# Write-out of the final SSM states at the end of the S5 generator: PSUM packing, evacuation engine and DMA queue

A Trainium2 kernel in Tile, reviewed for correctness before it was run.

## The reference

~~~python
import math
import jax, jax.numpy as jnp
from jax import lax
import numpy as np
D_MODEL = 2048
BATCH = 1
SEQ = 256
DEPTH = 1
DEC_BATCH = 8
DEC_SEQ = 8
PAST_LEN = 2048
PAGE_SIZE = 128
D_SSM = D_MODEL // 2
SSM_GROUP = 16
N_SSM_GROUPS = D_SSM // SSM_GROUP
SSM_STATE = 64
D_CONV = D_MODEL // 2
CONV_WIDTH = 31
D_IN_PROJ = D_SSM + 2 * D_CONV + 2 * D_MODEL
N_EXPERT_GROUPS = 4
EXPERTS_PER_GROUP = 8
N_EXPERTS = N_EXPERT_GROUPS * EXPERTS_PER_GROUP
TOP_K_IN_GROUP = 2
D_EXPERT = D_MODEL // 8
ALPHA = (2 * DEPTH) ** 0.25
BETA = (8 * DEPTH) ** -0.25
LN_EPS = 1e-5
ADA_CHUNKS = 6
kernel_name = "gated_s5_conformer_hmoe_decoder_step"
def _layer_norm(x, g=None, b=None):
    xf = x.astype(jnp.float32)
    mu = jnp.mean(xf, axis=-1, keepdims=True)
    var = jnp.mean(jnp.square(xf - mu), axis=-1, keepdims=True)
    y = (xf - mu) * lax.rsqrt(var + LN_EPS)
    if g is not None:
        y = y * g.astype(jnp.float32) + b.astype(jnp.float32)
    return y.astype(x.dtype)
def _complex_affine_combine(e1, e2):
    ar1, ai1, br1, bi1 = e1
    ar2, ai2, br2, bi2 = e2
    return (ar1 * ar2 - ai1 * ai2,
            ar1 * ai2 + ai1 * ar2,
            ar2 * br1 - ai2 * bi1 + br2,
            ar2 * bi1 + ai2 * br1 + bi2)
def _s5_scan(u, h0_re, h0_im, a_re, a_im, log_dt, b_re, b_im, c_re, c_im, d_skip):
    f32 = jnp.float32
    bsz, seq, _ = u.shape
    uf = u.astype(f32).reshape(bsz, seq, N_SSM_GROUPS, SSM_GROUP)
    a_re = a_re.astype(f32)
    a_im = a_im.astype(f32)
    dt = jnp.exp(log_dt.astype(f32))[:, None]
    mag = jnp.exp(dt * a_re)
    ang = dt * a_im
    ab_re = mag * jnp.cos(ang)
    ab_im = mag * jnp.sin(ang)
    den = jnp.square(a_re) + jnp.square(a_im)
    k_re = ((ab_re - 1.0) * a_re + ab_im * a_im) / den
    k_im = (ab_im * a_re - (ab_re - 1.0) * a_im) / den
    b_re = b_re.astype(f32)
    b_im = b_im.astype(f32)
    bb_re = k_re[..., None] * b_re - k_im[..., None] * b_im
    bb_im = k_re[..., None] * b_im + k_im[..., None] * b_re
    bu_re = jnp.einsum('bsgk,gpk->bsgp', uf, bb_re)
    bu_im = jnp.einsum('bsgk,gpk->bsgp', uf, bb_im)
    h0_re = h0_re.astype(f32)
    h0_im = h0_im.astype(f32)
    bu_re = bu_re.at[:, 0].add(ab_re * h0_re - ab_im * h0_im)
    bu_im = bu_im.at[:, 0].add(ab_re * h0_im + ab_im * h0_re)
    ar = jnp.broadcast_to(ab_re, bu_re.shape)
    ai = jnp.broadcast_to(ab_im, bu_re.shape)
    _, _, s_re, s_im = lax.associative_scan(_complex_affine_combine, (ar, ai, bu_re, bu_im), axis=1)
    y = (jnp.einsum('bsgp,gkp->bsgk', s_re, c_re.astype(f32))
         - jnp.einsum('bsgp,gkp->bsgk', s_im, c_im.astype(f32))
         + d_skip.astype(f32).reshape(N_SSM_GROUPS, SSM_GROUP) * uf)
    return (y.reshape(bsz, seq, D_SSM).astype(u.dtype),
            s_re[:, -1].astype(u.dtype), s_im[:, -1].astype(u.dtype))
def _causal_depthwise_conv(u, buf, w, b):
    padded = jnp.concatenate([buf.astype(u.dtype), u], axis=1)
    y = lax.conv_general_dilated(padded, w[:, None, :].astype(u.dtype), window_strides=(1,),
                                 padding='VALID', dimension_numbers=('NWC', 'WIO', 'NWC'),
                                 feature_group_count=D_CONV)
    return y + b, padded[:, -(CONV_WIDTH - 1):]
def _hier_moe(h, w_group, b_group, w_router, b_router, w_up, w_gate, w_down):
    f32 = jnp.float32
    bsz, seq, d = h.shape
    hf = h.reshape(bsz * seq, d)
    glog = (hf @ w_group).astype(f32) + b_group.astype(f32)
    gprob = jax.nn.softmax(glog, axis=-1)
    gsel = jnp.argmax(glog, axis=-1)
    p_g = jnp.take_along_axis(gprob, gsel[:, None], axis=1)
    elog = ((hf @ w_router).astype(f32) + b_router.astype(f32)).reshape(-1, N_EXPERT_GROUPS, EXPERTS_PER_GROUP)
    sel_idx = jnp.broadcast_to(gsel[:, None, None], (elog.shape[0], 1, EXPERTS_PER_GROUP))
    elog_sel = jnp.take_along_axis(elog, sel_idx, axis=1)[:, 0]
    topv, topi = lax.top_k(elog_sel, TOP_K_IN_GROUP)
    wts = jax.nn.softmax(topv, axis=-1) * p_g
    expert_idx = gsel[:, None] * EXPERTS_PER_GROUP + topi
    combine = jnp.sum(jax.nn.one_hot(expert_idx, N_EXPERTS, dtype=f32) * wts[..., None], axis=1)
    up = jnp.einsum('td,edf->tef', hf, w_up)
    gt = jnp.einsum('td,edf->tef', hf, w_gate)
    act = jax.nn.silu(gt) * up * combine.astype(h.dtype)[..., None]
    y = jnp.einsum('tef,efd->td', act, w_down)
    return y.reshape(bsz, seq, d)
def _layer(x, c, h0_re, h0_im, conv_buf,
           w_ada, b_ada, w_in, ssm_a_re, ssm_a_im, ssm_log_dt, ssm_b_re, ssm_b_im, ssm_c_re, ssm_c_im,
           ssm_d, w_s5_val, w_s5_gate, conv_w, conv_b, conv_ln_g, conv_ln_b, w_conv_pw, w_out,
           ln1_g, ln1_b, moe_w_group, moe_b_group, moe_w_router, moe_b_router,
           moe_w_up, moe_w_gate, moe_w_down, ln2_g, ln2_b):
    ada = jax.nn.silu(c) @ w_ada + b_ada
    sh1, sc1, g1, sh2, sc2, g2 = jnp.split(ada[:, None, :], ADA_CHUNKS, axis=-1)
    h = _layer_norm(x) * (1.0 + sc1) + sh1
    proj = h @ w_in
    u_s = proj[..., :D_SSM]
    u_c2 = proj[..., D_SSM:D_SSM + 2 * D_CONV]
    gates = jax.nn.sigmoid(proj[..., D_SSM + 2 * D_CONV:])
    g_s, g_c = gates[..., :D_MODEL], gates[..., D_MODEL:]
    y_s, hT_re, hT_im = _s5_scan(u_s, h0_re, h0_im, ssm_a_re, ssm_a_im, ssm_log_dt,
                                 ssm_b_re, ssm_b_im, ssm_c_re, ssm_c_im, ssm_d)
    y_s = jax.nn.gelu(y_s)
    br_s = (y_s @ w_s5_val) * jax.nn.sigmoid(y_s @ w_s5_gate)
    u_c = u_c2[..., :D_CONV] * jax.nn.sigmoid(u_c2[..., D_CONV:])
    v, new_buf = _causal_depthwise_conv(u_c, conv_buf, conv_w, conv_b)
    v = jax.nn.silu(_layer_norm(v, conv_ln_g, conv_ln_b))
    br_c = v @ w_conv_pw
    mix = (g_s * br_s + g_c * br_c) @ w_out
    x = _layer_norm(ALPHA * x + g1 * mix, ln1_g, ln1_b)
    h = _layer_norm(x) * (1.0 + sc2) + sh2
    ff = _hier_moe(h, moe_w_group, moe_b_group, moe_w_router, moe_b_router, moe_w_up, moe_w_gate, moe_w_down)
    x = _layer_norm(ALPHA * x + g2 * ff, ln2_g, ln2_b)
    return x, hT_re, hT_im, new_buf
def setup_inputs(seed: int = 0) -> dict:
    key = jax.random.key(seed)
    ks = iter(jax.random.split(key, 48))
    f32 = jnp.float32
    def nrm(shape, scale):
        return jax.random.normal(next(ks), shape, f32) * scale
    n_idx = jnp.arange(SSM_STATE, dtype=f32)
    inp = {}
    inp['x_prompt'] = nrm((BATCH, SEQ, D_MODEL), 1.0)
    inp['x_sample'] = nrm((DEC_BATCH, DEC_SEQ, D_MODEL), 1.0)
    inp['c_prompt'] = nrm((BATCH, D_MODEL), 1.0)
    inp['c_sample'] = nrm((DEC_BATCH, D_MODEL), 1.0)
    inp['state_ssm_re'] = nrm((DEPTH, DEC_BATCH, N_SSM_GROUPS, SSM_STATE), 0.3)
    inp['state_ssm_im'] = nrm((DEPTH, DEC_BATCH, N_SSM_GROUPS, SSM_STATE), 0.3)
    inp['state_conv'] = nrm((DEPTH, DEC_BATCH, CONV_WIDTH - 1, D_CONV), 0.5)
    inp['w_ada'] = nrm((DEPTH, D_MODEL, ADA_CHUNKS * D_MODEL), 0.5 * D_MODEL ** -0.5)
    inp['b_ada'] = nrm((DEPTH, ADA_CHUNKS * D_MODEL), 0.02)
    inp['w_in'] = nrm((DEPTH, D_MODEL, D_IN_PROJ), D_MODEL ** -0.5)
    inp['ssm_a_re'] = -0.5 + nrm((DEPTH, N_SSM_GROUPS, SSM_STATE), 0.01)
    inp['ssm_a_im'] = math.pi * n_idx + nrm((DEPTH, N_SSM_GROUPS, SSM_STATE), 0.01)
    inp['ssm_log_dt'] = jax.random.uniform(next(ks), (DEPTH, N_SSM_GROUPS), f32,
                                           minval=math.log(1e-3), maxval=math.log(1e-1))
    inp['ssm_b_re'] = nrm((DEPTH, N_SSM_GROUPS, SSM_STATE, SSM_GROUP), (2 * SSM_GROUP) ** -0.5)
    inp['ssm_b_im'] = nrm((DEPTH, N_SSM_GROUPS, SSM_STATE, SSM_GROUP), (2 * SSM_GROUP) ** -0.5)
    inp['ssm_c_re'] = nrm((DEPTH, N_SSM_GROUPS, SSM_GROUP, SSM_STATE), (2 * SSM_STATE) ** -0.5)
    inp['ssm_c_im'] = nrm((DEPTH, N_SSM_GROUPS, SSM_GROUP, SSM_STATE), (2 * SSM_STATE) ** -0.5)
    inp['ssm_d'] = nrm((DEPTH, D_SSM), 1.0)
    inp['w_s5_val'] = nrm((DEPTH, D_SSM, D_MODEL), D_SSM ** -0.5)
    inp['w_s5_gate'] = nrm((DEPTH, D_SSM, D_MODEL), D_SSM ** -0.5)
    inp['conv_w'] = nrm((DEPTH, CONV_WIDTH, D_CONV), CONV_WIDTH ** -0.5)
    inp['conv_b'] = nrm((DEPTH, D_CONV), 0.02)
    inp['conv_ln_g'] = 1.0 + nrm((DEPTH, D_CONV), 0.02)
    inp['conv_ln_b'] = nrm((DEPTH, D_CONV), 0.02)
    inp['w_conv_pw'] = nrm((DEPTH, D_CONV, D_MODEL), D_CONV ** -0.5)
    inp['w_out'] = nrm((DEPTH, D_MODEL, D_MODEL), BETA * D_MODEL ** -0.5)
    inp['ln1_g'] = 1.0 + nrm((DEPTH, D_MODEL), 0.02)
    inp['ln1_b'] = nrm((DEPTH, D_MODEL), 0.02)
    inp['moe_w_group'] = nrm((DEPTH, D_MODEL, N_EXPERT_GROUPS), D_MODEL ** -0.5)
    inp['moe_b_group'] = nrm((DEPTH, N_EXPERT_GROUPS), 0.01)
    inp['moe_w_router'] = nrm((DEPTH, D_MODEL, N_EXPERTS), D_MODEL ** -0.5)
    inp['moe_b_router'] = nrm((DEPTH, N_EXPERTS), 0.01)
    inp['moe_w_up'] = nrm((DEPTH, N_EXPERTS, D_MODEL, D_EXPERT), D_MODEL ** -0.5)
    inp['moe_w_gate'] = nrm((DEPTH, N_EXPERTS, D_MODEL, D_EXPERT), D_MODEL ** -0.5)
    inp['moe_w_down'] = nrm((DEPTH, N_EXPERTS, D_EXPERT, D_MODEL), BETA * D_EXPERT ** -0.5)
    inp['ln2_g'] = 1.0 + nrm((DEPTH, D_MODEL), 0.02)
    inp['ln2_b'] = nrm((DEPTH, D_MODEL), 0.02)
    return inp
def reference(x_prompt, x_sample, c_prompt, c_sample, state_ssm_re, state_ssm_im, state_conv,
              w_ada, b_ada, w_in, ssm_a_re, ssm_a_im, ssm_log_dt, ssm_b_re, ssm_b_im, ssm_c_re, ssm_c_im,
              ssm_d, w_s5_val, w_s5_gate, conv_w, conv_b, conv_ln_g, conv_ln_b, w_conv_pw, w_out,
              ln1_g, ln1_b, moe_w_group, moe_b_group, moe_w_router, moe_b_router,
              moe_w_up, moe_w_gate, moe_w_down, ln2_g, ln2_b):
    weights = (w_ada, b_ada, w_in, ssm_a_re, ssm_a_im, ssm_log_dt, ssm_b_re, ssm_b_im, ssm_c_re, ssm_c_im,
               ssm_d, w_s5_val, w_s5_gate, conv_w, conv_b, conv_ln_g, conv_ln_b, w_conv_pw, w_out,
               ln1_g, ln1_b, moe_w_group, moe_b_group, moe_w_router, moe_b_router,
               moe_w_up, moe_w_gate, moe_w_down, ln2_g, ln2_b)
    n_prompt = x_prompt.shape[0]
    zero_ssm = jnp.zeros((n_prompt, N_SSM_GROUPS, SSM_STATE), x_prompt.dtype)
    zero_conv = jnp.zeros((n_prompt, CONV_WIDTH - 1, D_CONV), x_prompt.dtype)
    xp, xs = x_prompt, x_sample
    p_re, p_im, p_conv, s_re, s_im, s_conv = [], [], [], [], [], []
    for l in range(DEPTH):
        lw = tuple(w[l] for w in weights)
        xp, hr, hi, cb = _layer(xp, c_prompt, zero_ssm, zero_ssm, zero_conv, *lw)
        p_re.append(hr); p_im.append(hi); p_conv.append(cb)
        xs, hr, hi, cb = _layer(xs, c_sample, state_ssm_re[l], state_ssm_im[l], state_conv[l], *lw)
        s_re.append(hr); s_im.append(hi); s_conv.append(cb)
    new_ssm_re_prompt = jnp.stack(p_re, axis=0)
    new_ssm_im_prompt = jnp.stack(p_im, axis=0)
    new_conv_prompt = jnp.stack(p_conv, axis=0)
    new_ssm_re_sample = jnp.stack(s_re, axis=0)
    new_ssm_im_sample = jnp.stack(s_im, axis=0)
    new_conv_sample = jnp.stack(s_conv, axis=0)
    return (xp, xs, new_ssm_re_prompt, new_ssm_im_prompt, new_conv_prompt,
            new_ssm_re_sample, new_ssm_im_sample, new_conv_sample)
_first_inputs = setup_inputs
def setup_inputs(seed=0):
    import zlib
    import numpy as np
    out = dict(_first_inputs(seed))
    spreads = {}
    factors = {'ssm_a_re': 63.886,
     'ssm_c_re': 26.365,
     'ssm_c_im': 25.365,
     'w_s5_gate': 15.823,
     'conv_b': 8.0,
     'conv_ln_g': 137.381,
     'conv_ln_b': 137.281,
     'moe_b_group': 164.596,
     'moe_b_router': 200.0,
     'ln2_g': 24.358,
     'ln2_b': 23.698,
     'ln1_g': 7.808,
     'ln1_b': 7.751,
     'ssm_d': 3.578,
     'moe_w_group': 4.282,
     'moe_w_router': 3.383,
     'moe_w_up': 2.82,
     'moe_w_gate': 3.069,
     'moe_w_down': 2.825}
    for name, (base, spread) in spreads.items():
        noise = np.random.default_rng([zlib.crc32(name.encode()), seed]).standard_normal(out[name].shape)
        drawn = base * np.exp(spread * noise) if base else spread * noise
        out[name] = __import__('jax').numpy.asarray(drawn.astype(out[name].dtype))
    for name, factor in factors.items():
        out[name] = (out[name] * factor).astype(out[name].dtype)
    return out
_narrow_inputs = setup_inputs
def setup_inputs(seed=0):
    out = dict(_narrow_inputs(seed))
    wider = {'ssm_a_re': 4.17, 'ssm_c_re': 3.6, 'ln2_g': 3.27, 'ln2_b': 3.28}
    for name, times in wider.items():
        mean = out[name].mean()
        out[name] = (mean + times * (out[name] - mean)).astype(out[name].dtype)
    return out
_drawn_inputs = setup_inputs
def setup_inputs(seed=0):
    import zlib
    import numpy as np
    out = dict(_drawn_inputs(seed))
    spreads = {}
    factors = {}
    for name, (base, spread) in spreads.items():
        noise = np.random.default_rng([zlib.crc32(name.encode()), seed]).standard_normal(out[name].shape)
        drawn = base * np.exp(spread * noise) if base else spread * noise
        out[name] = __import__('jax').numpy.asarray(drawn.astype(out[name].dtype))
    for name, factor in factors.items():
        out[name] = (out[name] * factor).astype(out[name].dtype)
    return out
~~~

## The kernel before

This version passed the check below.

Parts that the change does not touch are left out, as marked.

~~~python
import contextlib
import itertools
import math
import numpy as np
import concourse.bass as bass
import concourse.tile as tile
from concourse import mybir
F32 = mybir.dt.float32
F32R = mybir.dt.float32r
BF = mybir.dt.bfloat16
I32 = mybir.dt.int32
AF = mybir.ActivationFunctionType
OP = mybir.AluOpType
AX = mybir.AxisListType.X
PSUM = bass.MemoryType.PSUM
DRAM = bass.MemoryType.DRAM
D = 2048
KT = D // 128
SEQ = 256
NB = 8
TS = 8
T = SEQ + NB * TS
NS = 1 + NB
DS = 1024
NIN = 7168
G = 64
P = 64
NQ = 32
CW = 31
PS = CW - 1 + SEQ
PB = CW - 1 + TS
PW = PS + NB * PB + 2
NE = 32
FE = 256
ALPHA = 2.0 ** 0.25
EPS = 1e-5
TOK = ((0, 128), (128, 128), (256, 64))
CAP = [min(T, (2 * T) // (k + 1)) for k in range(NE)]
NGR = [-(-c // 32) for c in CAP]
ALWAYS = [[4, 2]] + 3 * [[4]] + (NE - 6) * [[1]] + 2 * [[]]
TILES_OF = []
# ... lines 42 to 56 left out
ORDER = rank_order()
assert sorted(ORDER) == list(range(NE))
FINS = ORDER[-2 - 4:-2]
LATE = FINS[-2:]
GROUPS, TILES, RARE = [], [], []
GBASE = [0] * NE
# ... lines 63 to 69 left out
NG = len(GROUPS)
NT = len(TILES)
PACK, PACKS = {}, []
# ... lines 73 to 83 left out
C_ID, C_TAU, C_N = 0, 128, 192
R_TRI, R_IO, R_EI, R_31E, R_RG, R_G32, R_SEL = 0, 128, 256, 257, 289, 389, 489
R_SEQ = R_SEL + 8
R_CAP = R_SEQ + 3 * NS
R_N = R_CAP + NE
E_S1, E_S2, E_SEL, E_EI, E_GB, E_TK, E_RW, E_COL = 0, 32, 96, 160, 161, 162, 166, 168
E_N = E_COL + 4 * NT
# ... lines 91 to 124 left out
def build(tc, A, O):
    nc = tc.nc
    V, S, GP, PE, SY = nc.vector, nc.scalar, nc.gpsimd, nc.tensor, nc.sync
    opened = []
    def pool(**k):
        cm = tc.tile_pool(**k)
# ... lines 131 to 142 left out
    def acc():
        return pp.tile([128, 512], F32, name="acc", tag="acc", bufs=4)
    def s5p(name="s5p"):
        return pp.tile([128, 512], F32, name=name, tag="s5p", bufs=2)
    def tpp(name="tpp"):
        return pp.tile([128, 512], F32, name=name, tag="tpp", bufs=1)
    def stg(name="stg", shape=(128, T), dt=F32):
        return pa.tile(list(shape), dt, name=name, tag="stg", bufs=7)
    def mm(out, l, r, a, b, skip=True):
        return PE.matmul(out, lhsT=l, rhs=r, start=a, stop=b, skip_group_check=skip)
    tt, ts, stt = V.tensor_tensor, V.tensor_scalar, V.scalar_tensor_tensor
    gt = GP.tensor_tensor
    kc = p0.tile([128, C_N], F32, name="kc")
# ... lines 156 to 158 left out
    ones = p0.tile([128, 128], F32, name="ones")
    GP.memset(ones, 1.0)
    ada = p0.tile([128, 96, NS], F32, name="ada", tag="ada")
    scT = p0.tile([128, KT, 32], F32, name="scT", tag="scT")
    bT = p0.tile([128, 96], F32, name="bT", tag="bT")
    vT = p0.tile([128, 64], F32, name="vT")
    pair = p0.tile([128, 512], F32, name="pair", tag="g2")[:, 0:64]
    pv_ = ident.rearrange("p (a h s) -> p a h s", a=2, h=2)
    tt(pair.rearrange("p (a s) -> p a s", a=2), pv_[:, :, 0], pv_[:, :, 1], op=OP.add)
    cwS = p0.tile([128, 8, 4, 8], F32, name="cwS", tag="cwT")
    oneh = p0.tile([128, 32], F32, name="oneh")
    sp = p0.tile([128, 8, 32], F32, name="sp", tag="sp")
    xT_d = dr.tile([KT, 128, T], F32, name="xT_d")
    up_d = dr.tile([8, 128, PW], F32, name="up_d")
    gt_d = dr.tile([32, 128, T], F32, name="gt_d")
    B_d = dr.tile([2, 8, 128, 256], F32R, name="B_d")
    u_d = dr.tile([2, 8, 128, T], F32R, name="u_d")
    us_d = dr.tile([8, 128, T], F32, name="us_d")
    e_d = dr.tile([94, DS], F32, name="e_d")
# ... lines 178 to 183 left out
    def raw_tile():
        return pa.tile([128, 1024], F32, name="raw", tag="raw", bufs=4)
    cN = pa.tile([128, 256], F32, name="cN", tag="stg", bufs=7)
    SY.dma_start(out=cN[:, 0:128], in_=A["c_sample"].rearrange("b (k p) -> (b k) p", p=128))
    SY.dma_start(out=cN[:KT, 128:256], in_=A["c_prompt"].rearrange("b (k p) -> (b k) p", p=128))
    xt = [pr2.tile([128, D], F32, name=f"xt{i}", tag=("Wa", "Wb", "S")[i]) for i in range(3)]
# ... lines 190 to 197 left out
    S.activation(cN[:KT, 128:256], cN[:KT, 128:256], AF.Silu)
    ps = tpp()
    PE.transpose(ps[:, 0:128], cN[:, 0:128], ident)
    PE.transpose(ps[:, 128:144], cN[:KT, 128:256], ident[:KT, :KT])
    V.tensor_copy(scT[:, :, 1:NS].rearrange("p k b -> p b k"), ps[:, 0:128].rearrange("p (b k) -> p b k", b=NB))
    V.tensor_copy(scT[:, :, 0], ps[:, 128:144])
    def bias_rows():
        bn = stg("bn")
        S.dma_start(out=bn[:96, :128], in_=A["b_ada"][0].rearrange("(k p) -> k p", p=128))
        ps = tpp()
        PE.transpose(ps[:, :96], bn[:96, :128], ident[:96, :96])
        V.tensor_copy(bT, ps[:, :96])
        for part in (1, 4):
# ... lines 211 to 216 left out
    rawu = pa.tile([128, 2560], F32, name="rawu", tag="U")
    more = [rawu[:, 1024 * i:1024 * i + 1024] for i in range(2)]
    more.append(pa.tile([128, 1024], F32, name="rawc", tag="ct"))
# ... lines 220 to 233 left out
    def ada_set(cols):
        ps = pp.tile([128, 512], F32, name="adp", tag="adp", bufs=1)
        for k in range(0, KT, 2):
# ... lines 237 to 240 left out
            yield
        es = [stg("ae")[:, :256] for i in range(2)]
        for i, e in enumerate(es):
            S.copy(e, ps[:, 256 * i:256 * i + 256])
        yield
        tp = tpp()
        for i in range(4):
            mm(tp[:, 64 * i:64 * i + 64], es[i // 2][:, 128 * (i % 2):128 * (i % 2) + 128], pair, True, True)
        tv = tp[:, :256].rearrange("p (i a s) -> p a i s", i=4, a=2)
        for a, c in enumerate(cols):
            f = c // 128
# ... lines 252 to 262 left out
    xnT = [pr2.tile([128, 8, T], F32, name=f"xnT{h}", tag=("Y0", "Y1")[h]) for h in range(2)]
    sdb = p0.tile([128, T], F32, name="sdb", tag="sdb")
    def ln0():
        st = stg("st")
        mv = stg("mv")
        for i, (t0, n) in enumerate(TOK):
            for c in range(4):
# ... lines 270 to 276 left out
        for k in range(KT):
            ps = s5p()
            for i, (t0, n) in enumerate(TOK):
                PE.transpose(ps[:, t0:t0 + n], xt[i][:n, 128 * k:128 * k + 128], ident[:n, :n])
            S.copy(xnT[k // 8][:, k % 8, :], ps[:, :T])
            yield
        ps = tpp()
        for i, (t0, n) in enumerate(TOK):
            mm(ps[:, t0:t0 + n], bc(mv[:n, 24 + i:25 + i], [n, 128]), ident[:n, :n], True, True)
        V.tensor_copy(sdb, ps[:, :T])
        yield
    h_hi = pa.tile([128, KT, T], F32R, name="h_hi", tag="H0")
    h_lo = pa.tile([128, KT, T], F32R, name="h_lo", tag="H1")
# ... lines 290 to 294 left out
    def make_h(k):
        h = stg("h")[:, :T]
        modulate(h, xnT[k // 8][:, k % 8, :], ada[:, 16 + k, :], ada[:, k, :])
        S.copy(h_hi[:, k, :], h)
# ... lines 299 to 313 left out
    def s5_setup():
        misc = pa.tile([128, 1280], F32, name="misc", tag="us")
# ... lines 316 to 319 left out
        V.tensor_copy(pr[64:96, :128].rearrange("q (h p) -> q h p", h=2), bc(pr[64:96, 128:130, None], [32, 2, 64]))
        ps = tpp()
        PE.transpose(ps[:, :96], pr[:96, :128], ident[:96, :96])
        are, aim, ldt = sp[:, 0, :], sp[:, 1, :], sp[:, 2, :]
        V.tensor_copy(sp[:, 0:3, :], ps[:, :96].rearrange("p (a q) -> p a q", a=3))
        w = pa.tile([128, 16, 32], F32, name="w5", tag="mk")
# ... lines 326 to 336 left out
        cos = pr1.tile([128, NQ, 64], F32, name="cos", tag="ta")
        sin = pr1.tile([128, NQ, 64], F32, name="sin", tag="tb")
        a = pr2.tile([128, NQ, 64], F32, name="ta_", tag="Wa")
        b = pr2.tile([128, NQ, 64], F32, name="tb_", tag="Wb")
        n = pr2.tile([128, NQ, 64], F32, name="tn_", tag="S")
# ... lines 342 to 386 left out
        bN = pr2.tile([128, 2, NQ, 16], F32, name="bN", tag="T")
        for r, nm in enumerate(("ssm_b_re", "ssm_b_im")):
            GP.dma_start(out=bN[:, r], in_=A[nm][0].rearrange("(q h) p k -> (h p) q k", h=2))
        bb = pr2.tile([128, 2, NQ, 16], F32, name="bb", tag="Wb")
        t2 = pr2.tile([128, 2, NQ, 16], F32, name="t2", tag="Wa")
# ... lines 392 to 398 left out
        pad = pr2.tile([128, 8, 2, 128], F32, name="padB", tag="S")
# ... lines 400 to 406 left out
        for f2 in range(4):
            ps = tpp()
            for i in range(4):
                PE.transpose(ps[:, 128 * i:128 * i + 128], pad[:, 2 * f2 + i // 2, i % 2, :], ident)
            bh, bl = (pr2.tile([128, 512], F32R, name=n, tag="pd", bufs=2) for n in ("bh", "bl"))
            S.copy(bh, ps)
# ... lines 413 to 417 left out
        cN = pr2.tile([128, 2, 8, 2, 64], F32, name="cN", tag="Wa")
# ... lines 419 to 422 left out
        Cl = pr1.tile([128, 2, NQ, 32], F32, name="Cl", tag="tc")
        cst["Cl"] = Cl
        GP.memset(Cl, 0.0)
        for r in range(2):
            for f4 in range(2):
                ps = tpp()
                for i in range(4):
                    PE.transpose(ps[:, 128 * i:128 * i + 128], cN[:, r, 4 * f4 + i].rearrange("p d k -> p (d k)"), ident)
                pv = ps.rearrange("p (j h k) -> p j h k", j=16, h=2)
                for h in range(2):
# ... lines 433 to 438 left out
        for i, nm in enumerate(("ln1_g", "ln1_b")):
            GP.dma_start(out=vn[32 + 16 * i:48 + 16 * i, :128], in_=A[nm][0].rearrange("(k p) -> k p", p=128))
        ps = tpp()
        PE.transpose(ps[:, :64], vn[:64, :128], ident[:64, :64])
        V.tensor_copy(vT, ps[:, :64])
        yield 700
        h0 = p0.tile([128, 2, NB, NQ], F32, name="h0", tag="h0")
        cst["h0"] = h0
        for r, nm in enumerate(("state_ssm_re", "state_ssm_im")):
            v = A[nm][0].rearrange("b (q h) p -> (b q) (h p)", h=2)
            for i in range(2):
                GP.dma_start(out=h0s[:, 256 * r + 128 * i:256 * r + 128 * i + 128], in_=v[128 * i:128 * i + 128])
        yield 0
        ps = tpp()
        for i in range(4):
            PE.transpose(ps[:, 128 * i:128 * i + 128], h0s[:, 128 * i:128 * i + 128], ident)
        V.tensor_copy(h0.rearrange("p r b q -> p (r b q)"), ps)
        yield 500
    def split(raw_ap, n):
        hi = pa.tile([128, 1024], F32R, name="whi", tag="whi", bufs=2)
        lo = pa.tile([128, 1024], F32R, name="wlo", tag="wlo", bufs=2)
# ... lines 460 to 511 left out
    cwn = pa.tile([32, DS], F32, name="cwn", tag="whi", bufs=2)
    GP.dma_start(out=cwn[:CW], in_=A["conv_w"][0])
    def taps():
        ps = tpp()
        pick = ident[:CW, 0:32].rearrange("p (r s) -> p s r", s=4)
        for c in range(8):
# ... lines 518 to 545 left out
    def ev_us(j, ps):
        uf = stg("uf")[:, :T]
        uh, ul = stg("uh", (128, T), F32R), stg("ul", (128, T), F32R)
        S.copy(uf, ps)
        S.dma_start(out=us_d[j], in_=uf)
# ... lines 551 to 563 left out
    def ev_ua(j, ps):
        c = j - 8
        uca[c] = stg("uca")
        S.copy(uca[c][:, :T], ps)
        pd = pds[c] = pr2.tile([128, PW], F32, name="pd", tag="pd", bufs=2)
        GP.dma_start(out=pd[:4 * (CW - 1), 32:288].rearrange("p (i c) -> p i c", i=2), in_=sc[:, :, 128 * c:128 * c + 128])
    def ev_ub(j, ps):
        c = j - 16
        s = stg("ucb")
        S.activation(s[:, :T], ps, AF.Sigmoid)
        a, pd = uca.pop(c), pds.pop(c)
        tt(a[:, :T], a[:, :T], s[:, :T], op=OP.mult)
        def tail():
            ps_ = pd[:, PS:PS + NB * PB].rearrange("p (b t) -> p b t", b=NB)
            tp = tpp()
            for i in range(2):
                PE.transpose(tp[:, 120 * i:120 * i + 120], pd[:120, 32 + 128 * i:160 + 128 * i], ident[:120, :120])
            S.copy(ps_[:, :, 0:CW - 1], tp[:, :240].rearrange("p (b t) -> p b t", b=NB))
            S.copy(ps_[:, :, CW - 1:], a[:, SEQ:T].rearrange("p (b t) -> p b t", b=NB))
            S.copy(pd[:, CW - 1:PS], a[:, :SEQ])
            GP.memset(pd[:, 0:CW - 1], 0.0)
            GP.memset(pd[:, PW - 2:], 0.0)
            GP.dma_start(out=up_d[c], in_=pd)
            tp = tpp()
            PE.transpose(tp[:94, :128], a[:, 226:320], ident)
            e = stg("uce")
            V.tensor_copy(e[:94, :128], tp[:94, :128])
            GP.dma_start(out=e_d[:, 128 * c:128 * c + 128], in_=e[:94, :128])
        later.append(tail)
    def ev_g(j, ps):
        s = stg("gt")
        S.activation(s[:, :T], ps, AF.Sigmoid)
        S.dma_start(out=gt_d[j - 24], in_=s[:, :T])
    y_hl = {}
    spare = {}
    def s5():
        cos, sin, Cl, h0 = (cst[k] for k in ("cos", "sin", "Cl", "h0"))
        mag, cm, sm = sp[:, 3, :], sp[:, 4, :], sp[:, 5, :]
        fp = p0.tile([128, 2, NQ], F32, name="fp")
        def load(ft):
            Bs = pr2.tile([128, 4, 2, 128], F32R, name="Bs", tag="Bq", bufs=1)
            us = pa.tile([128, 4, T], F32R, name="us", tag="us")
# ... lines 606 to 613 left out
        spare["T"] = pr2.tile([128, 1920], F32, name="s5T", tag="T")
        spare["S"] = pr2.tile([128, 2048], F32, name="s5S", tag="S")
        tA, tB = (spare[k][:, :1280].rearrange("p (s q t) -> p s q t", s=5, q=4) for k in "TS")
        y_hl["hi"] = pr2.tile([128, 8, T], F32R, name="y_hi", tag="Y0")
        y_hl["lo"] = pr2.tile([128, 8, T], F32R, name="y_lo", tag="Y1")
        for b in range(4):
            q0 = 8 * b
            W = (pr2.tile([128, 5, 8, 64], F32, name="Wre", tag="Wa"),
                 pr2.tile([128, 5, 8, 64], F32, name="Wim", tag="Wb"))
            mk = pa.tile([128, 8, 64], F32, name="mk", tag="mk")
# ... lines 624 to 634 left out
            for f in range(2):
                ft = 2 * b + f
                Bs, us = stack
                for j in range(4):
                    for r in range(2):
                        ps = s5p()
                        mm(ps[:, :T], Bs[:, j, r, :], us[:, j, :], True, True)
                        S.copy(W[r][:, :, 4 * f + j, :], ps[:, :T].rearrange("p (s t) -> p s t", s=5))
                if ft < 7:
                    stack = load(ft + 1)
                qs = slice(q0 + 4 * f, q0 + 4 * f + 4)
                t1, t2 = tA, tB
                wr, wi = (x[:, :, 4 * f:4 * f + 4, :] for x in W)
                for w in range(2):
                    tt(reg(t2, w), reg(wr, w), tab(sin, w, qs), op=OP.mult)
                    tt(reg(t1, w), reg(wi, w), tab(sin, w, qs), op=OP.mult)
                    yield (2600, 1000)[w]
                    tt(reg(wr, w), reg(wr, w), tab(cos, w, qs), op=OP.mult)
                    tt(reg(wi, w), reg(wi, w), tab(cos, w, qs), op=OP.mult)
                    yield (2600, 1000)[w]
                tt(wr, wr, t1, op=OP.add)
                tt(wi, wi, t2, op=OP.subtract)
                yield 2900
            t3 = stg("t3").rearrange("p (a x) -> p a x", x=64)
            for s in range(4):
                if s:
                    gr, gi = W[0][:, s - 1, :, 63], W[1][:, s - 1, :, 63]
                    cms, sms = cm[:, q0:q0 + 8], sm[:, q0:q0 + 8]
                    a = [t3[:, i, :8] for i in range(4)]
                    tt(a[0], cms, gr, op=OP.mult)
                    tt(a[1], sms, gi, op=OP.mult)
                    tt(a[2], cms, gi, op=OP.mult)
                    tt(a[3], sms, gr, op=OP.mult)
                    tt(a[0], a[0], a[1], op=OP.subtract)
                    tt(a[2], a[2], a[3], op=OP.add)
                    for r in range(2):
                        x = W[r][:, s, :, 0]
                        tt(x, x, a[2 * r], op=OP.add)
                    yield 1300
                for r in range(2):
                    x = W[r][:, s].rearrange("p q t -> p (q t)")
                    V.tensor_tensor_scan(x, mk.rearrange("p q t -> p (q t)"), x, 0.0, op0=OP.mult, op1=OP.add)
                yield 1300
            V.memset(mk.rearrange("p q (s t) -> p q s t", t=TS)[:, :, :, 0:1], 0.0)
            for r in range(2):
                ws = W[r][:, 4].rearrange("p q (s t) -> p q s t", s=NB)
                tv = t3[:, r, :64].rearrange("p (q s) -> p q s", q=8)
                tt(tv, bc(mag[:, q0:q0 + 8, None], [128, 8, NB]),
                   h0[:, r, :, q0:q0 + 8].rearrange("p b q -> p q b"), op=OP.mult)
                tt(ws[:, :, :, 0], ws[:, :, :, 0], tv, op=OP.add)
                x = W[r][:, 4].rearrange("p q t -> p (q t)")
                V.tensor_tensor_scan(x, mk.rearrange("p q t -> p (q t)"), x, 0.0, op0=OP.mult, op1=OP.add)
                yield 1000
            for f in range(2):
                ft = 2 * b + f
                qs = slice(q0 + 4 * f, q0 + 4 * f + 4)
                sr, t1 = tB, tA
                wr, wi = (x[:, :, 4 * f:4 * f + 4, :] for x in W)
                for w in range(2):
                    tt(reg(sr, w), reg(wr, w), tab(cos, w, qs), op=OP.mult)
                    tt(reg(t1, w), reg(wi, w), tab(sin, w, qs), op=OP.mult)
                    yield (2600, 1000)[w]
                    tt(reg(wr, w), reg(wr, w), tab(sin, w, qs), op=OP.mult)
                    tt(reg(wi, w), reg(wi, w), tab(cos, w, qs), op=OP.mult)
                    yield (2600, 1000)[w]
                tt(sr, sr, t1, op=OP.subtract)
                tt(wi, wi, wr, op=OP.add)
                yield 2900
                py = tpp("py")
                for r, sv in enumerate((sr, wi)):
                    V.tensor_copy(fp[:, r, qs], sv[:, 3, :, 63])
                    V.tensor_copy(h0[:, r, :, qs], sv[:, 4].rearrange(
                        "p q (s t) -> p s q t", s=NB)[:, :, :, TS - 1])
                for j in range(4):
                    for r, sv in enumerate((sr, wi)):
                        mm(py[32 * j:32 * j + 32, :T], Cl[:, r, 4 * ft + j, :], sv[:, :, j, :], r == 0, r == 1)
                yg, ur = stg("yg"), stg("ur")[:, :T]
                GP.dma_start(out=ur, in_=us_d[ft])
                stt(yg[:, :T], ur, vT[:, ft:ft + 1], py[:, :T], op0=OP.mult, op1=OP.add)
                S.activation(yg[:, :T], yg[:, :T], AF.Gelu_apprx_tanh)
                S.copy(y_hl["hi"][:, ft, :], yg[:, :T])
                tt(y_hl["lo"][:, ft, :], yg[:, :T], y_hl["hi"][:, ft, :].bitcast(F32), op=OP.subtract)
                yield 900
        for r, (np_, ns_) in enumerate((("re_p", "re_s"), ("im_p", "im_s"))):
            tp = tpp()
            e = stg("fe")
            PE.transpose(tp[:32, :128], fp[:, r, :], ident)
            V.tensor_copy(e[:32, :128], tp[:32, :128])
            GP.dma_start(out=O[np_][0, 0].rearrange("(q h) p -> q (h p)", h=2), in_=e[:32, :128])
            for i in range(2):
                tp = tpp()
                PE.transpose(tp[:, :128], h0[:, r, 4 * i:4 * i + 4, :].rearrange("p b q -> p (b q)"), ident)
                e = stg("fe")
                V.tensor_copy(e[:, :128], tp[:, :128])
                GP.dma_start(out=O[ns_][0, 4 * i:4 * i + 4].rearrange("b (q h) p -> (b q) (h p)", h=2),
                             in_=e[:, :128])
            yield 500
    vv = {}
    wide = pa.tile([128, 4, 8, 32], F32, name="wide", tag="ct")
    vf = pa.tile([128, 8, T], F32, name="vf", tag="U")
    def conv():
        for c in range(8):
            gt(wide, bc(cwS[:, c, :, :, None], [128, 4, 8, 32]), bc(oneh[:, None, None, :], [128, 4, 8, 32]), op=OP.mult)
            for t0, n, o0, m in ((0, CW - 3 + SEQ, 0, SEQ), (PS, NB * PB - 2, SEQ, NB * TS)):
                xs = [spare[k][:, 1280 + 304 * i:1584 + 304 * i] for k in "TS" for i in range(2)]
                for j, x in enumerate(xs):
                    v = up_d[c, 32 * j:32 * j + 32, t0:t0 + n]
                    GP.dma_start(out=x[:, :n], in_=bass.AP(v.tensor, v.offset, [[1, 4]] + list(v.ap)))
                yield 3500
                ps, lead = s5p("cv"), None
                for r in range(8):
                    rows = slice(0, 128 if r < 7 else 96)
                    for j in (3, 0, 1, 2):
                        x = xs[j][rows]
                        if o0:
                            x = x.rearrange("p (b t) -> p b t", b=NB)[:, :, 4 * r:4 * r + TS]
                        else:
                            x = x[:, 4 * r:4 * r + SEQ]
                        with tc.issue_after(lead.ins) if lead else contextlib.nullcontext():
                            lead = mm(ps[32 * j:32 * j + 32, :m], wide[rows, j, r, :], x, r == 0, r == 7)
                S.activation(vf[:, c, o0:o0 + m], ps[:, :m], AF.Identity, bias=vT[:, 8 + c:9 + c])
                yield 2000
    def conv_norm():
        yield 3000
        GP.dma_start(out=O["conv_p"][0, 0], in_=e_d[0:30])
        GP.dma_start(out=O["conv_s"][0, :, CW - 1 - TS:CW - 1], in_=e_d[30:94].rearrange("(b t) c -> b t c", b=NB))
        ps = s5p()
        for c in range(8):
            mm(ps[:, :T], ones, vf[:, c, :], c == 0, c == 7)
        yield 4000
        mu = stg("cmu")[:, :T]
        ts(mu, ps[:, :T], 1.0 / DS, None, op0=OP.mult)
        ps = s5p()
        for c in range(8):
            tt(vf[:, c, :], vf[:, c, :], mu, op=OP.subtract)
            sq = stg("csq")[:, :T]
            S.activation(sq, vf[:, c, :], AF.Square)
            yield 450
            mm(ps[:, :T], ones, sq, c == 0, c == 7)
        yield 1500
        va, tm = stg("cva")[:, :T], stg("ctm")[:, :T]
        rs = wide.rearrange("p j r x -> p (j r x)")[:, :T]
        ts(va, ps[:, :T], 1.0 / DS, None, op0=OP.mult)
        rstd_(va, tm, rs)
        yield 4500
        for c in range(8):
            v = vf[:, c, :]
            tt(v, v, rs, op=OP.mult)
            S.activation(v, v, AF.Silu, bias=vT[:, 24 + c:25 + c], scale=vT[:, 16 + c:17 + c])
            yield 450
    def conv_out():
        v_ = pa.tile([128, 2, 8, T], F32R, name="vhl", tag="H1")
        vv["hi"], vv["lo"] = v_[:, 0], v_[:, 1]
        for c in range(8):
            S.copy(vv["hi"][:, c, :], vf[:, c, :])
            tt(vv["lo"][:, c, :], vf[:, c, :], vv["hi"][:, c, :].bitcast(F32), op=OP.subtract)
            yield 450
    ahead, due = [], []
    def run_main(gens, sides=(), extra=None, before=None):
        def last():
            if ahead:
                prod, k0, hl, fn, sd, ev = ahead.pop()
                if fn:
                    fn()
                due.extend(later)
                later.clear()
                prod(k0, *hl)
                while due:
                    due.pop(0)()
                for x, ns in sd:
                    x.give(ns)
                if ev:
                    ev.give(1.0)
        for g in gens:
            for load, prod, k0 in g:
                hl = load(k0)
                last()
                ahead.append((prod, k0, hl, before, sides, extra))
                before = None
        if not gens:
            last()
# ... lines 816 to 819 left out
    def ada_g2():
        psg = pp.tile([128, 512], F32, name="adp", tag="adp", bufs=1)
# ... lines 822 to 836 left out
        g2.extend(p0.tile([128, 512], F32R, name="g2hl", tag=t) for t in ("g2", "scT"))
# ... lines 838 to 842 left out
    PACE = dict(s5=2100, conv=1900)
# ... lines 844 to 854 left out
    SD = [(side, PACE["s5"]), (cside, PACE["conv"])]
# ... lines 856 to 862 left out
    m = pa.tile([128, KT, T], F32, name="m", tag="H0")
    m_hi, m_lo = [], []
    vh = (lambda k: vv["hi"][:, k, :]), (lambda k: vv["lo"][:, k, :])
    def ev_pw(j, ps):
        gc = stg("gc")[:, :T]
        GP.dma_start(out=gc, in_=gt_d[16 + j])
        tt(m[:, j, :], gc, ps, op=OP.mult)
# ... lines 870 to 876 left out
    def ev_val(j, ps):
        val[j] = stg("val")
        S.copy(val[j][:, :T], ps)
    def ev_gate(j, ps):
        if not m_lo:
            m_hi.append(pa.tile([128, KT, T], F32R, name="m_hi", tag="H1"))
            m_lo.extend(pr.tile([128, 4, T], F32R, name=f"m_lo{i}", tag=t)
                        for i, (pr, t) in enumerate(((pr1, "ta"), (pr1, "tb"), (pr1, "tc"), (pr2, "Bq"))))
        s, gs = stg("sg"), stg("gs")
        GP.dma_start(out=gs[:, :T], in_=gt_d[j])
        S.activation(s[:, :T], ps, AF.Sigmoid)
# ... lines 888 to 895 left out
    r = pa.tile([128, KT, T], F32, name="r", tag="H0")
    xw = [pr2.tile([128, 512 * n], F32R, name=f"t_{t}", tag=t)
# ... lines 898 to 901 left out
    kr = pa.tile([128, R_N], F32, name="kr", tag="us")
    w36 = pr2.tile([128, KT, 36], F32, name="w36", tag="pd", bufs=2)
    wg = pr2.tile([128, 1780], F32, name="wg", tag="T")
# ... lines 905 to 908 left out
    sums = p0.tile([128, 8], F32, name="sums")
    lg, lb = vT[:, 32:48], vT[:, 48:64]
    bal = p0.tile([128, KT], F32, name="bal")
    def prep():
# ... lines 913 to 920 left out
        GP.memset(wst, 0.0)
        sc = stg("sc")
        bt, gb, b2, q = sc[:, 0:16], sc[:, 16:32], sc[:, 32:48], sc[:, 48:56]
        ts(bal, lb, ALPHA, None, op0=OP.mult)
        V.tensor_reduce(q[:, 0:1], lb, axis=AX, op=OP.add)
        ps = tpp()
        mm(ps[:, 0:1], ones, q[:, 0:1], True, True)
        ts(q[:, 1:2], ps[:, 0:1], 1.0 / D, None, op0=OP.mult)
# ... lines 929 to 951 left out
        for k4 in range(4):
            ps = tpp()
            for k in range(4):
                PE.transpose(ps[:108, 128 * k:128 * k + 128], gx[:, 4 * k4 + k, :], ident)
            S.copy(gTv[k4], ps[:108].rearrange("p (f kk) -> p kk f", kk=4))
        ps = tpp()
        for k in range(KT):
            mm(ps[:108, :36], gx[:, k, :], w36[:, k, :], k == 0, False)
# ... lines 960 to 963 left out
    kb = pa.tile([128, T], F32, name="kb", tag="mk")
    def pre_out(j):
        if j < KT:
            x = xr[j] = stg("xr")[:, :T]
            GP.dma_start(out=x, in_=xT_d[j])
            tt(x, x, sdb, op=OP.mult)
            if j >= 4:
                tt(x, x, kb, op=OP.subtract)
    rgs = pa.tile([128, 3, T], F32, name="rgs", tag="ct")
    def fin_out(j):
        g, rj = stg("rg") if j == 3 else rgs[:, j % 3, :], r[:, j, :]
        sq = stg("sq")[:, :T]
        if j < KT - 2:
            S.activation(sq, rj, AF.Square)
# ... lines 978 to 980 left out
        def sums_():
            for i, (w, x) in enumerate(((wst[:, j, 0:32], rj), (wst[:, j, 32:64], sq))):
                mm(psm[1][c + 32 * i:c + 32 * i + 32, :T], w, x, j < 2, j >= KT - 2)
            ps = tpp()
            for i, (t0, n) in enumerate(TOK):
                mm(psm[2][:n, 36 * i:36 * i + 36], g[:, t0:t0 + n], w36[:, j, :], i + j == 0, False)
                PE.transpose(ps[:n, 128 * i:128 * i + 128], g[:, t0:t0 + n], ident)
            t = [x.rearrange("p (k b q) -> p b k q", k=4, b=4)[:, j % 4] for x in parts_of[j // 4]]
            pv = ps[:, :384].rearrange("p (i q k) -> p i k q", i=3, k=4)
# ... lines 990 to 1035 left out
    rbp = [p0.tile([128, n], F32, name="rb", tag=t) for n, t in ((T, "sdb"), (8 * CW, "cwT"), (256, "sp"))]
    rbp.append(pr2.tile([128, 4 * T], F32, name="rb", tag="Bq"))
    h1 = pa.tile([128, 16, T], F32, name="h1", tag="H1")
# ... lines 1039 to 1050 left out
    x1tok = [pr1.tile([128, D], F32, name=f"x1tok{i}", tag=("ta", "tb", "tc")[i]) for i in range(3)]
    def x1(i):
        t0, n = TOK[i]
        for k4 in range(4):
            ps = acc()
            ph = slice(0, 128) if i < 2 else slice(64 * (k4 // 2), 64 * (k4 // 2) + 64)
            for k in range(4):
# ... lines 1058 to 1060 left out
                else:
                    PE.transpose(o, x, ident)
            c0 = 512 * (k4 if i < 2 else k4 % 2)
            S.activation(x1tok[i][ph, c0:c0 + 512], ps[ph], AF.Identity, bias=xs[ph, 1, i:i + 1],
# ... lines 1065 to 1070 left out
    ke = p0.tile([128, E_N + 160], F32, name="ke", tag="ada")
    SY.dma_start(out=ke[:, :E_N], in_=A["ke"])
    by_hand = tc.manual_schedule(engines={PE.engine, S.engine})
    by_hand.__enter__()
    S.activation(sums[:, 4:5], sums[:, 3:4], AF.Sqrt)
    sm_ = stg("Sm")[:, :T]
    V.tensor_copy(sm_, psm[1][:, :T])
    rt = cut(3, 36)
# ... lines 1079 to 1090 left out
    xs = p0.tile([128, 2, 3], F32, name="xs")
# ... lines 1092 to 1126 left out
    vs = p0.tile([128, 3, 108], F32R, name="vs", tag="h0")
# ... lines 1128 to 1133 left out
    for i, (t0, n) in enumerate(TOK):
        PE.transpose(psv[:108, t0:t0 + n], vs[:n, i, :].bitcast(F32), ident[:n, :n])
    fill("g")
    rows = stg("rows")[:108, :T]
    V.tensor_copy(rows, psv[:108, :T])
    for i, (t0, n) in enumerate(TOK):
# ... lines 1140 to 1145 left out
    wt = p0.tile([128, 2, 3], F32, name="wt")
    tab = p0.tile([1, 193], I32, name="tab")
    tid = p0.tile([128, NT], F32, name="tid")
    BIG = 1e30
# ... lines 1150 to 1178 left out
    bft = pr2.tile([128, 352], BF, name="bft", tag="pd", bufs=2)
# ... lines 1180 to 1188 left out
    V.memset(oneb, 1.0)
    pc = tpp("pc")
    for i in range(3):
        for j in range(i + 1):
# ... lines 1193 to 1207 left out
    ts(ltm, keyr[:32], c4[:, 1:2], None, op0=OP.is_lt)
    po = tpp("po")
    mm(po[:, 192:224], bc(c4[:, 0:1], [32, 128]), ltm, True, True)
    ts(gtm, keyr[:32], c4[:, 1:2], None, op0=OP.is_gt)
# ... lines 1212 to 1240 left out
    oht = pr2.tile([128, 3, 2 * T], F32R, name="oht", tag="T")
    po2 = [cut(3, 1) for c in range(2)]
    rso = [pr2.tile([108, T], F32R, name="rso", tag="pd", bufs=2) for h in range(2)]
# ... lines 1244 to 1265 left out
    NL, NR = 7, 4
    phi = pm.tile([128, 2, 256], F32R, name="phi")
    XS = pm.tile([128, KT, 2 * T + 32], F32, name="XS")
    ring = [pm.tile([128, 2048], F32, name=f"ring{i}") for i in range(NL)]
# ... lines 1270 to 1302 left out
    sli = cut(2, 3).bitcast(I32)
    pq = tpp("pq")
    wl = pm.tile([128, 2 * NT], F32, name="wl")
    ov = cut(33 + 12 * NT)
# ... lines 1307 to 1354 left out
    free += [pm2.tile([128, 2048], F32, name=f"ring{NL + i}") for i in range(NR)]
    S1, S2, SEL = ke[:, E_S1:E_S1 + 32], ke[:, E_S2:E_S2 + 64], ke[:, E_SEL:E_SEL + 64]
    A1 = [pm2.tile([128, 128], F32, name=f"A1_{i}") for i in range(2)]
    for a in A1:
        GP.memset(a, 0.0)
    iota1 = p0.tile([128, T], F32, name="iota1", tag="sdb")
    GP.iota(iota1, pattern=[[1, T]], base=1, channel_multiplier=0, allow_small_or_imprecise_dtypes=True)
    hots = [pm2.tile([128, SEQ + 192], F32R, name=f"hot{i}") for i in range(2)]
# ... lines 1363 to 1365 left out
    cla, clb = p0.tile([128, 256], F32R, name="cls", tag="sp"), p0.tile([128, 161], F32, name="clu", tag="cwT")
    hots = [(hots[0], cla[:, :128]), (hots[1], cla[:, 128:])]
    oc, u = clb[:, 33:].rearrange("p (j c) -> p j c", j=4), clb[:, :33]
    th = p0.tile([128, 33], F32, name="th", tag="bT")
    GP.iota(th, pattern=[[TS, 33]], base=SEQ + 1 - TS, channel_multiplier=0, allow_small_or_imprecise_dtypes=True)
    GP.memset(th[:, 0:1], 0.0)
    plo = p0.tile([128, 2, 256], F32R, name="plo", tag="h0")
    tidg = p0.tile([128, len(PACKS)], F32, name="tidg")
    wu = p0.tile([128, NT], F32, name="wu")
# ... lines 1375 to 1399 left out
    HS, HB = 20, 300
    def soon(rk):
        return tc.high_priority(offset=HB) if HB and ORDER.index(rk) >= HS else contextlib.nullcontext()
    def stage_a(tl, n):
        x = []
        for t in tl:
# ... lines 1406 to 1410 left out
            else:
                if ng == 4:
                    drain("b")
                xg = operands(t, pm2.tile([128, KT, 32 * ng], F32, name="xg", tag=f"xg{ng}", bufs=2 if ng == 1 else 1))
            x.append((t, s5p("up") if ng == 2 else tpp("up"), xg))
        if tl and rk == FINS[-3]:
            before_late()
# ... lines 1418 to 1493 left out
    FT = 5
    FL = 8
    ZB = 6
    SA, SB = 4, 1
    fins, fx, late, lt = {}, [], {}, {}
    mv2 = pm2.tile([128, 3, 16], F32, name="mv2")
    def before_fin(t):
# ... lines 1501 to 1503 left out
        if not fx:
            fx.append(pm2.tile([128, D], F32, name="fx", tag="xg4", bufs=1))
            fx.append(pm2.tile([128, 2, 128], F32R, name="hx", tag="a4", bufs=1))
# ... lines 1507 to 1540 left out
    def stage_b(t, ps, rare=None):
        rk, ng, g0, _ = TILES[t]
        sg = pm2.tile([128, FE], F32, name="sg", tag="sg", bufs=1)
        aT = pm2.tile([128, 2, 32 * ng], F32, name="aT", tag="aT", bufs=2)
# ... lines 1545 to 1553 left out
        elif ng == 4:
            hot, cl = masks(tid[:, t:t + 1], 128)
            z = pm2.tile([128, D], F32, name="zb", tag="xg4", bufs=1)
# ... lines 1557 to 1563 left out
        pq = pp.tile([128, 512], F32, name="pq", tag="adp", bufs=1)
        pt = pq[:, 256:]
        w_ = wl[:, t:t + 1]
        if ng < 4:
            part = pm2.tile([128, 2 * FE], F32, name="part", tag="part", bufs=1)
# ... lines 1569 to 1571 left out
        if ng == 4:
            a = pm2.tile([128, FE], F32, name="a4", tag="a4", bufs=1)
# ... lines 1574 to 1578 left out
        elif ng == 2:
            a = pm2.tile([128, FE], F32, name="a2", tag="a4", bufs=1)
# ... lines 1581 to 1653 left out
        else:
            if kind == "z":
                if s0 == 0:
                    pk["z"] = {}
                    for c in (0, 2, 1, 3):
                        while len([1 for k, _ in todo if k == "z"]) > (4 if c in (0, 2) and ZB == 6 else 0):
                            tick()
                        pk["z"][c] = pm2.tile([128, 512], F32, name="z", tag="z", bufs=ZB)
# ... lines 1662 to 1675 left out
    def before_late():
        GP.tensor_copy(fx[0][:, 768:896].rearrange("p (c l) -> p c l", c=4),
                       bc(ke[:, None, E_S1:E_S1 + 32], [128, 4, 32]))
        for n, rk in enumerate(LATE):
            t = tile_of(rk)
            xg = pm2.tile([128, KT, 32], F32, name="xg", tag="z", bufs=ZB)
# ... lines 1682 to 1686 left out
        def row(t):
            L = late[t]
# ... lines 1689 to 1728 left out
    def norm2():
# ... lines 1730 to 1732 left out
        def columns():
            ps = acc()
            PE.transpose(ps[:, :32], rows, ident[:32, :32])
            S.copy(cols, ps[:, :32])
        def wide(i, c):
# ... lines 1738 to 1812 left out
    def late_add(t, pd):
        L = late[t]
# ... lines 1815 to 1824 left out
    def late_norm(t):
# ... lines 1826 to 1830 left out
        def mean():
            mm(ps[:, 0:1], same, st[:, 0:1], True, True)
            ts(mu, ps[:, 0:1], -1.0 / D, None, op0=OP.mult)
            S.activation(pm2.tile([128, 512], F32, name="sq", tag="z", bufs=ZB), x, AF.Square, bias=mu, accum_out=st[:, 1:2])
# ... lines 1835 to 1868 left out
    DF = 4
# ... lines 1870 to 1875 left out
    def rare():
        eng = (PE, V, S, GP, SY)
        with when(192, 0, eng):
            for t in RARE:
                rk = TILES[t][0]
                with when(160 + rk, TILES[t][3], eng):
                    e = SY.value_load(tab[0:1, 128 + rk:129 + rk], min_val=0, max_val=NE - 1)
                    def chunk(c):
                        return fetch(e, c, pm2.tile([128, D], F32, name="wx", tag="xg4", bufs=1))
                    ng = TILES[t][1]
                    xg = operands(t, beside(32 * ng * KT).rearrange("p (k l) -> p k l", k=KT))
                    ps = tpp("up")
                    for c in range(4):
                        w = chunk(c)
# ... lines 1890 to 1895 left out
    for n, rk in enumerate(ORDER[:-2]):
# ... lines 1897 to 1904 left out
        if n == NE - 3:
            by_hand3 = tc.manual_schedule(engines={e.engine for e in (PE, S, V, GP)})
            by_hand3.__enter__()
            S.activation(sums[:, 4:5], mv2[:, 0, 10:11], AF.Silu, scale=0.0, bias=0.0)
# ... lines 1909 to 1930 left out
_OUTS = [("y_p", (1, SEQ, D)), ("y_s", (NB, TS, D)), ("re_p", (1, 1, G, P)), ("im_p", (1, 1, G, P)),
         ("conv_p", (1, 1, CW - 1, DS)), ("re_s", (1, NB, G, P)), ("im_s", (1, NB, G, P)),
         ("conv_s", (1, NB, CW - 1, DS))]
_INS = ["x_prompt", "x_sample", "c_prompt", "c_sample", "state_ssm_re", "state_ssm_im", "state_conv",
# ... lines 1935 to 1938 left out
def kernel(**inputs):
# ... lines 1940 to 1944 left out
    A = {n[3:]: nc.dram_tensor(n, a.shape, mybir.dt.from_np(a.dtype), kind="ExternalInput").ap()
         for n, a in arrays.items()}
    O = {n: nc.dram_tensor(f"out_{n}", s, F32, kind="ExternalOutput").ap() for n, s in _OUTS}
# ... lines 1948 to 1952 left out
~~~

## The change

The end of `s5()` transposes the final prompt and sample states and stores them to `re_p`, `re_s`, `im_p` and `im_s`. The new version packs the three transposes of each component into one PSUM bank and evacuates them with two ScalarE copies. It then issues the three stores from the ScalarE queue. This takes the work off VectorE, which is the busy engine in this phase, and off the GpSimd queue, and it needs one turn of the single `tpp` slot per component instead of three.

~~~diff
--- before.py
+++ after.py
@@ -716,19 +716,19 @@
                 tt(y_hl["lo"][:, ft, :], yg[:, :T], y_hl["hi"][:, ft, :].bitcast(F32), op=OP.subtract)
                 yield 900
         for r, (np_, ns_) in enumerate((("re_p", "re_s"), ("im_p", "im_s"))):
             tp = tpp()
-            e = stg("fe")
-            PE.transpose(tp[:32, :128], fp[:, r, :], ident)
-            V.tensor_copy(e[:32, :128], tp[:32, :128])
-            GP.dma_start(out=O[np_][0, 0].rearrange("(q h) p -> q (h p)", h=2), in_=e[:32, :128])
             for i in range(2):
-                tp = tpp()
-                PE.transpose(tp[:, :128], h0[:, r, 4 * i:4 * i + 4, :].rearrange("p b q -> p (b q)"), ident)
-                e = stg("fe")
-                V.tensor_copy(e[:, :128], tp[:, :128])
-                GP.dma_start(out=O[ns_][0, 4 * i:4 * i + 4].rearrange("b (q h) p -> (b q) (h p)", h=2),
-                             in_=e[:, :128])
+                PE.transpose(tp[:, 128 * i:128 * i + 128], h0[:, r, 4 * i:4 * i + 4, :].rearrange("p b q -> p (b q)"),
+                             ident)
+            PE.transpose(tp[:32, 256:384], fp[:, r, :], ident)
+            e, e1 = stg("fe"), stg("fe")
+            S.copy(e[:, :256], tp[:, :256])
+            S.copy(e1[:32, :128], tp[:32, 256:384])
+            for i in range(2):
+                S.dma_start(out=O[ns_][0, 4 * i:4 * i + 4].rearrange("b (q h) p -> (b q) (h p)", h=2),
+                            in_=e[:, 128 * i:128 * i + 128])
+            S.dma_start(out=O[np_][0, 0].rearrange("(q h) p -> q (h p)", h=2), in_=e1[:32, :128])
             yield 500
     vv = {}
     wide = pa.tile([128, 4, 8, 32], F32, name="wide", tag="ct")
     vf = pa.tile([128, 8, T], F32, name="vf", tag="U")
~~~

## The check

The check is the build for the chip, then a run in the instruction-level simulator with its race detector on. The run must end, and the outputs must be finite and agree with the reference within bounds. The ways it can end:

A. it passes
B. a data race: two accesses to the same memory (SBUF, PSUM or DRAM) that nothing orders, a PSUM bank conflict among them
C. a semaphore race: a wait that different increments can meet, or an increment or clear that is not ordered with a wait and can change what the wait sees
D. deadlock or hang: instructions wait on each other for ever, whether the build finds the cycle, the simulator stops, or the run times out
E. NaN or inf turns up in an output or on the way
F. wrong values: finite, but they differ from the reference by more than the check allows
G. a read of memory that was never written or still holds another tile's data, or an access out of bounds
H. the build refuses the kernel: no space, an operand or instruction that the hardware rules do not allow, or a check of the builder such as low-precision accumulation
I. the chip stops the program with an error

## The review, before the run

**PSUM packing.** `tpp()` gives `[128, 512]` fp32, which is one 2 KiB bank. The three transposes use columns 0–127, 128–255 and 256–383 of it. The ranges are disjoint and end below 512. The third covers only partitions 0–31, matching `fp[:, r, :]` of shape `[128, 32]`. A later transpose in the bank may clear written-bits, but the Trainium skill's PSUM page says `first_mm` clears bits and leaves data. Nothing accumulates here, so the earlier columns survive. The kernel already packs this way with unequal partition counts: `PE.transpose(ps[:n, 128 * i:128 * i + 128], ...)` with n = 128, 128, 64.

**Uninitialised reads.** `S.copy(e[:, :256], tp[:, :256])` reads exactly what the two `h0` transposes wrote. `S.copy(e1[:32, :128], tp[32 rows, 256:384])` reads only the 32 written rows. Columns 384–511 and rows 32–127 of the third block are never read. The stores read only the copied parts of `e` and `e1`.

**Ordering on the bank.** PE writes `tp`, then ScalarE reads it. Both go through the tile, so Tile orders them. All three transposes precede both copies in code, so no PE write to this tile follows a read. The next `tpp` user waits for release, which needs both copies. VectorE no longer touches this tile.

**Layout.** `e[:, 128 * i:...]` holds `(b q)` on partitions for batches 4i to 4i+3 and `(h p)` on columns. The destination view is the old one and i selects the same half on both sides. `e1` goes to `O[np_]` as before. `np_` and `ns_` are not swapped.

**DMA.** The copy and the store are both on ScalarE, but they are connected through tiles `e` and `e1`, so the semaphore wait is generated. Queue order is not relied on. There is no cast: fp32 to fp32 from HWDGE is legal, and `S.dma_start(out=us_d[j], in_=uf)` is precedent. Each store has a distinct DRAM range. The staging slot is released only after the stores that read it complete.

**Slots, the least trusted place.** One `tp` now needs two `stg` tiles before release, where each `tp` needed one before. `stg` has 7 slots and `tpp` has 1. A cycle would need `e1` to wait for slots whose holders all need a later `tpp`. Candidates are the `uca` tiles kept for `tail`, which transposes `a[:, 226:320]` into `tpp`. Likely about two can be pending there. With `e` and `e1` that makes four of seven.

`e` also frees itself: its release needs only its copy and two stores, none of which depends on `e1`. The scheduler may issue those stores while `e1` waits. The `t3`, `yg` and `ur` tiles come earlier and finish without this `tp`. On the second trip, `r = 1`, four `fe` tiles may be live, and the first pair drains by DMA alone.

**Lifetimes.** `fp` and `h0` have their last writes in the preceding `b` loop, and the transposes read them afterwards. `vs` and `plo` reuse tag `h0` later and wait for those reads.

**Generator pacing.** There is still one `yield 500` per component, and no yield falls between taking `tp` and its last read. Another generator cannot place a `tpp` request inside the group.

**Manual schedules.** The visible `by_hand` region over PE and S starts long after `y_hl` has been consumed, so these instructions lie outside it.

**Numerics.** A ScalarE copy of fp32 PSUM replaces a VectorE copy. Both are fp32 internally, so values are unchanged. The same path already evacuates `uf` and `val`.

What remains is a schedule shift disturbing something in the omitted lines.

A 94%, B 1%, C 0.5%, D 2.5%, E 0.3%, F 0.7%, G 0.5%, H 0.4%, I 0.1%.

Forecast: A

## The result

The version passed the check. It also gave the right result on a Trainium2 chip.

## Why

**The bank.** All three transposes write one `tpp()` tile, `[128, 512]` fp32, which is one bank. Their columns are 0–127, 128–255 and 256–383. The Trainium skill's PSUM page says a matmul that starts a group clears written-bits over the bank, in the quadrants it writes, and leaves the data. No transpose here adds to an earlier one, so the third leaves the first two blocks intact. Had the third block started at column 128, it would have overwritten rows 0–31 of the second, and part of `re_s` and `im_s` would have been finite and wrong.

**The partial block.** `PE.transpose(tp[:32, 256:384], fp[:, r, :], ident)` fills only 32 rows, because `fp[:, r, :]` has `NQ` = 32 columns. The copy `S.copy(e1[:32, :128], tp[:32, 256:384])` reads exactly those rows. A copy of all 128 rows would have read PSUM that these transposes never wrote.

**Why there are two staging tiles.** `stg()` makes tiles of `(128, T)`, with T = 256 + 8 · 8 = 320 columns. The two sample blocks take 256 columns and fit in `e`. All three blocks take 384 and do not. A single copy into `e[:, :384]` would have run past the tile, so with the default `stg` shape the third block needs a second tile.

**Order from PE to ScalarE to DMA.** The transposes write `tp`, the copies read it, and the stores read `e` and `e1`. Each link passes through a tile, so Tile generates the waits. Copy and store now share the ScalarE queue, but nothing relies on that. All three transposes stand before both copies in code, and Tile serialises two engines' accesses to one bank of a tile even where their columns differ, the first copy against the third transpose included. So PE does not write this tile while ScalarE reads it.

**Destinations.** Half i of `e` goes to `O[ns_][0, 4 * i:4 * i + 4]`, with the same index that chose `h0[:, r, 4 * i:4 * i + 4, :]`. `e1` goes to `O[np_]`. Exchanging the halves would give plausible finite states in the wrong batches.

**Data lifetime.** `fp` and `h0` receive their last values in the loop `for b in range(4):`, which ends before this code. Within each of its passes the old `h0` slice is read for the scan seed before `V.tensor_copy(h0[:, r, :, qs], ...)` replaces it.

**Slots.** In code order, `tp` is first written, then `e`, then `e1`. `tp` is the holder of the single `tpp` slot, and it is released only after both copies. A cycle would need one of the two copies to wait for a `stg` slot that cannot come free until a later `tpp` tile gets its slot. The `uca` tiles are candidates: `ev_ua` writes them first, and `tail` transposes from them into `tpp`. Likely about two can be pending. With `e` and `e1` that is four of seven. `ada_set` also holds two `ae` tiles until it gets a `tpp` tile; whether it runs at this point is not shown in the printed lines, and with them the count would be six. The build found no deadlock.

**Numerics.** A ScalarE copy replaces a VectorE copy of fp32 PSUM. `S.copy(uf, ps)` already took the same path in the version that passed.

**Not settled.** The exact number of `stg` tiles live at this point depends on pacing in lines left out. No run shows how few slots would still have sufficed, and no timing is shown, so the intended gain is not established.

## On a chip

The version also gave the right result on a Trainium2 chip, so its correctness there is seen for the run reported. By the skill's PSUM page, a bank collision depends on when two engines meet and is not arbitrated by the hardware. Safety beyond that run therefore rests on the tile dependencies in the code, not on the pass itself.

## The review in hindsight

The review forecast A, and that was right. The deciding steps were the column ranges in one bank, the match between written and read rows, and the count of `stg` slots against the single `tpp` slot.

It has two small flaws. It never checked the width of `e`: `stg` gives 320 columns, so 256 fit and the full 384 would not, so at that shape the third block needs a second tile. It also printed the second copy's source as `tp[32 rows, 256:384]`, where the code has `tp[:32, 256:384]`.

The argument "The scheduler may issue those stores while `e1` waits" leans on reordering, since in code the stores of `e` follow the copy into `e1`. The count of four of seven slots did not need it. The 2.5% left on D was reasonable, because the pacing lines are left out.

## What to carry to other kernels

When several small results are packed into one PSUM bank, check that their column or partition ranges are disjoint, that no matmul or transpose that starts a group clears the written-bits of a group still accumulating there, that each read of the bank by one engine is ordered against the writes into it by another, and that each copy reads only the rows that were written. Compare the packed width with the width of the tile that receives it. When one PSUM slot is now held until several staging tiles are filled, count the staging slots whose release itself depends on that PSUM slot.
